# A change to a kernel

A Trainium2 kernel in Tile. Each change is traced through the code before it is run; then its result is given, and at the end why.

## The inputs

From the reference program:

~~~python
D_MODEL = 1024
BATCH = 1
SEQ = 256
DEPTH = 2
HEAD_DIM = 64
N_ATTN_HEADS = 8
N_KV_GROUPS = 2
GQA_RATIO = N_ATTN_HEADS // N_KV_GROUPS
ATTN_WIDTH = N_ATTN_HEADS * HEAD_DIM
N_MLP_GROUPS = 8
MLP_WIDTH = N_MLP_GROUPS * HEAD_DIM
MIX_WIDTH = ATTN_WIDTH + MLP_WIDTH
KV_WIDTH = N_KV_GROUPS * HEAD_DIM
N_BRANCH = 3
GATE_WIDTH = N_ATTN_HEADS * N_BRANCH
IN_SIZES = [ATTN_WIDTH] + [KV_WIDTH] * 6 + [GATE_WIDTH, MLP_WIDTH, MLP_WIDTH]
IN_WIDTH = ATTN_WIDTH + 6 * KV_WIDTH + GATE_WIDTH + 2 * MLP_WIDTH
ROT_DIM = HEAD_DIM // 4
ROPE_THETA = 500000.0
CMP_LEN = 32
CMP_STRIDE = 16
CMP_HIDDEN = 256
SEL_LEN = 64
N_SELECT = 16
WINDOW = 512
Q_BLOCK = 128
CHUNK = 128
D_FF = 2816
CONV_WIDTH = 3
PLE_DIM = 256
NORM_EPS = 1e-6
NEG = -1e30
FORCED = 1e9
kernel_name = "hybrid_nsa_gmlp_convffn_trunk"
_drawn_inputs = setup_inputs
def setup_inputs(seed: int = 0) -> dict:
    key = jax.random.key(seed)
    ks = jax.random.split(key, 32)
    L = DEPTH
    def nrm(k, shape, scale):
        return jax.random.normal(k, shape, dtype=jnp.float32) * scale
    def gain(k, shape):
        return 1.0 + nrm(k, shape, 0.05)
    return {
        "x": nrm(ks[0], (BATCH, SEQ, D_MODEL), 1.0),
        "p": nrm(ks[1], (DEPTH, BATCH, SEQ, PLE_DIM), 1.0),
        "pre_mix_g": gain(ks[2], (L, D_MODEL)),
        "w_in": nrm(ks[3], (L, D_MODEL, IN_WIDTH), D_MODEL ** -0.5),
        "cmp_pe": nrm(ks[4], (L, 2, CMP_LEN, HEAD_DIM), 0.1),
        "cmp_w1": nrm(ks[5], (L, 2, CMP_LEN * HEAD_DIM, CMP_HIDDEN), (CMP_LEN * HEAD_DIM) ** -0.5),
        "cmp_b1": nrm(ks[6], (L, 2, CMP_HIDDEN), 0.02),
        "cmp_w2": nrm(ks[7], (L, 2, CMP_HIDDEN, HEAD_DIM), CMP_HIDDEN ** -0.5),
        "cmp_b2": nrm(ks[8], (L, 2, HEAD_DIM), 0.02),
        "gmlp_ln_g": gain(ks[9], (L, MLP_WIDTH)),
        "gmlp_ln_b": nrm(ks[10], (L, MLP_WIDTH), 0.02),
        "gmlp_ws": nrm(ks[11], (L, N_MLP_GROUPS, CHUNK, CHUNK), 0.5 * CHUNK ** -0.5),
        "gmlp_bs": 1.0 + nrm(ks[12], (L, N_MLP_GROUPS, CHUNK), 0.1),
        "attn_out_g": gain(ks[13], (L, ATTN_WIDTH)),
        "mlp_out_g": gain(ks[14], (L, MLP_WIDTH)),
        "w_o": nrm(ks[15], (L, MIX_WIDTH, D_MODEL), MIX_WIDTH ** -0.5),
        "post_mix_g": gain(ks[16], (L, D_MODEL)),
        "pre_ffn_g": gain(ks[17], (L, D_MODEL)),
        "w_up": nrm(ks[18], (L, D_MODEL, 2 * D_FF), D_MODEL ** -0.5),
        "conv_w": nrm(ks[19], (L, CONV_WIDTH, 2 * D_FF), CONV_WIDTH ** -0.5),
        "conv_b": nrm(ks[20], (L, 2 * D_FF), 0.02),
        "w_down": nrm(ks[21], (L, D_FF, D_MODEL), D_FF ** -0.5),
        "post_ffn_g": gain(ks[22], (L, D_MODEL)),
        "ple_norm_g": gain(ks[23], (L, D_MODEL)),
        "w_ple_gate": nrm(ks[24], (L, D_MODEL, D_MODEL), D_MODEL ** -0.5),
        "w_ple_proj": nrm(ks[25], (L, PLE_DIM, D_MODEL), PLE_DIM ** -0.5),
    }
def setup_inputs(seed=0):
    import zlib
    import numpy as np
    out = dict(_drawn_inputs(seed))
    spreads = {}
    factors = {'cmp_b1': 3.416, 'gmlp_ln_g': 5.071, 'gmlp_ln_b': 23.874, 'ple_norm_g': 7.337}
    for name, (base, spread) in spreads.items():
        noise = np.random.default_rng([zlib.crc32(name.encode()), seed]).standard_normal(out[name].shape)
        drawn = base * np.exp(spread * noise) if base else spread * noise
        out[name] = __import__('jax').numpy.asarray(drawn.astype(out[name].dtype))
    for name, factor in factors.items():
        out[name] = (out[name] * factor).astype(out[name].dtype)
    return out
~~~

## The kernel

This version passes the check below. Parts that the changes do not touch are left out, as marked.

~~~python
from contextlib import ExitStack
import numpy as np
import concourse.bass as bass
import concourse.tile as tile
from concourse import mybir
from concourse._compat import with_exitstack
F32 = mybir.dt.float32
F32R = mybir.dt.float32r
BF = mybir.dt.bfloat16
AF = mybir.ActivationFunctionType
ALU = mybir.AluOpType
P = 128
L = 2
S = 256
D = 1024
NF = 22
EPS = 1e-6
NEG = -1e30
QCOLS = [h * 64 + d for j in range(4) for h in (j, j + 4) for d in range(64)]
HEADS = [h for j in range(4) for h in (j, j + 4)]
GCOLS = [h * 3 + b for b in range(3) for h in HEADS]
C_KV = list(range(512, 768)) + list(range(768, 896)) + list(range(1024, 1152))
C_Q = QCOLS
C_V = list(range(896, 1024)) + list(range(1152, 1280)) + [1280 + c for c in GCOLS]
C_U = list(range(1304, 1816))
C_G = list(range(1816, 2328))
PAR = {}
# ... lines 28 to 31 left out
NPAR = _o
NGAIN = 24
ROW = {}
_o = 0
for _n, _w in (("ln_g", 512), ("ln_b", 512), ("post_mix", 1024), ("pre_ffn", 1024), ("post_ffn", 1024)):
    ROW[_n] = (_o, _w)
    _o += _w
NROW = _o
CST = {}
_o = 0
for _n, _w in (("cos", 32), ("sin", 32), ("ccos", 16), ("csin", 16), ("mask", 256), ("cmask", 32),
               ("cones", 32), ("blk", 8), ("fold", 128), ("ident", 128)):
    CST[_n] = (_o, _w)
    _o += _w
NCST = _o
CHUNKS = []
CHUNKS += [(k, 2048) for k in (("KV", 0), ("KV", 1), ("Q", 0), ("Q", 1), ("G", 0), ("G", 1), ("w1", 0, 0), ("w1", 0, 1),
                               ("U", 0), ("U", 1), ("w1", 1, 0), ("w1", 1, 1))]
CHUNKS += [(("V", 0), 1120), (("V", 1), 1120)]
CHUNKS += [(("wo", i), 2048) for i in (2, 3, 0, 1)]
CHUNKS += [(("proj",), 2048)]
LAG = 7
TAIL = 3
FFN = []
_d = 0
for _f in range(NF):
    FFN.append(("up", _f))
    if _f >= LAG and (_f - LAG) % 2 == 1 and _d < 11 - TAIL:
        FFN.append(("down", _d))
        _d += 1
FFN += [("down", i) for i in range(_d, 11)]
CHUNKS += [(k, 2048) for k in FFN]
CHUNKS += [(("gate", n, i), 2048) for n in range(2) for i in range(2)]
NCH = len(CHUNKS)
CIDX = {c[0]: i for i, c in enumerate(CHUNKS)}
COFF = []
_o = 0
for _l in range(L):
    for _k, _w in CHUNKS:
        COFF.append(_o)
        _o += P * _w
WTOT = _o
HL_BUFS = 5
RAW_BUFS = 3
M_BUFS = 16
G_BUFS = 6
QX = 7
WU = 9
NUP = 0
XA = 3
TK = (0, 0, 0)
AX = (3, 0)
HK = (1, 2, 6, 8, 13)
EL, TL, VL = 1, 2, 3
EV = 4
FL = [1.0] * 20
@with_exitstack
def tile_trunk(ctx: ExitStack, tc: tile.TileContext, x, pT, wst, par, rows, wsT, cst, out):
    nc = tc.nc
    E = ctx.enter_context
    keep = E(tc.tile_pool(name="keep", bufs=1))
    rawp = E(tc.tile_pool(name="rawp", bufs=RAW_BUFS))
    hlp = E(tc.tile_pool(name="hlp", bufs=HL_BUFS))
    parp = E(tc.tile_pool(name="parp", bufs=2))
    mp = E(tc.tile_pool(name="mp", bufs=M_BUFS))
    gp = E(tc.tile_pool(name="gp", bufs=G_BUFS))
    x0p = E(tc.tile_pool(name="x0p", bufs=1))
    kp = E(tc.tile_pool(name="kp", bufs=1))
    x1p = E(tc.tile_pool(name="x1p", bufs=1))
    sm = E(tc.tile_pool(name="sm", bufs=16))
    psp = E(tc.tile_pool(name="psp", bufs=8, space=bass.MemoryType.PSUM))
    E(tc.manual_schedule())
    cnt = [0]
    def nm(s):
        cnt[0] += 1
        return f"{s}_{cnt[0]}"
    def m(cols=512, dt=F32):
        return mp.tile([P, cols], dt, tag="m", name=nm("m"))
    def grow():
        return gp.tile([P, 512], F32, tag="g", name=nm("g"))
    def ps():
        return psp.tile([P, 512], F32, tag="ps", name=nm("ps"))
    def small(c=1):
        return sm.tile([P, c], F32, tag=f"s{c}", name=nm("s"), bufs={1: 16, 2: 16, 6: 2, 8: 6}.get(c, 4 if c < 48 else 2))
    raws, hls = {}, {}
    st = {"dma": 0, "split": 0, "col": 0, "old": 0, "due": 0, "l": 0}
    finished = set()
    pend = []
    NT = L * NCH
    def emit_dma(parts=1):
        i = st["dma"]
        if i >= NT:
            return
        w = CHUNKS[i % NCH][1]
        r = rawp.tile([P, 2048], F32, tag="raw", name=nm("raw"))
        src = wst[COFF[i]:COFF[i] + P * w].rearrange("(p c) -> p c", p=P)
# ... lines 128 to 145 left out
    def split_high():
# ... lines 147 to 149 left out
        if a == 0:
            hls[i] = hlp.tile([P, 2, 2048], F32R, tag="hl", name=nm("hl"))
# ... lines 152 to 156 left out
        if b == w:
            st["col"] = 0
            st["split"] += 1
    def split_low():
        i, a, b, last, g = pend.pop(0)
        r, t = raws[i], hls[i]
        hi = t[:, 0, a:b].bitcast(F32)
        if g is None:
            nc.vector.tensor_tensor(t[:, 1, a:b], r[:, a:b], hi, op=ALU.subtract)
        else:
            nc.vector.scalar_tensor_tensor(t[:, 1, a:b], r[:, a:b], g, hi, op0=ALU.mult, op1=ALU.subtract)
        if last:
            raws.pop(i)
            emit_dma()
    def can_split():
        return st["split"] < NT and st["split"] - st["old"] < HL_BUFS
    def tick():
        st["due"] += 512
        while st["due"] > 0:
            if pend:
                split_low()
            if not can_split():
                st["due"] = 0
                return
            split_high()
            st["due"] -= pend[-1][2] - pend[-1][1]
    def wget(l, key, upto=2048):
        i = l * NCH + CIDX[key]
        while st["split"] < i or st["split"] == i and st["col"] < upto:
            assert can_split(), (key, st)
            split_high()
        while pend and (pend[0][0] < i or pend[0][0] == i and pend[0][1] < upto):
            split_low()
        return hls[i]
    def wdone(l, *keys):
        for key in keys:
            finished.add(l * NCH + CIDX[key])
        while st["old"] in finished:
            hls.pop(st["old"])
            st["old"] += 1
    h = keep.tile([P, 2, D], F32, name="h")
    cs = keep.tile([P, NCST], F32, name="cs")
    pts = {}
    def load_par(l):
        pts[l] = parp.tile([P, NPAR], F32, tag="par", name=nm("par"))
        nc.sync.dma_start(pts[l], par[l])
    def load_row(l, name):
        o, w = ROW[name]
        g = [grow() for _ in range(w // 512)]
        for i, v in enumerate(g):
            nc.sync.dma_start(v, rows[l, o + i * 512:o + (i + 1) * 512].partition_broadcast(P))
        return g
    o, w = CST["ident"]
    pts[0] = parp.tile([P, NPAR], F32, tag="par", name=nm("par"))
    nc.sync.dma_start(cs[:, o:o + w], cst[:, o:o + w])
    start_x = [(t, n) for t in range(2) for n in range(2)]
    raw0 = rawp.tile([P, 2048], F32, tag="raw", name=nm("raw"))
# ... lines 214 to 225 left out
    def C(n):
        o, w = CST[n]
        return cs[:, o:o + w]
    ident = C("ident")
    nhalf = keep.tile([P, 1], F32, name="nhalf")
    nc.vector.memset(nhalf, -0.5)
    junk = keep.tile([P, 512], BF, name="junk")
    sc = keep.tile([P, 2, 128], F32, name="sc")
    def new_x0():
        return x0p.tile([P, 2, 8, S], F32R, tag="x0", name=nm("X0"))
# ... lines 236 to 246 left out
    def rstd_of(ss, n):
# ... lines 248 to 254 left out
        return r
    def xpose(src, X, k0, t):
        b = ps()
        for c in range(4):
            nc.tensor.transpose(b[:, c * P:(c + 1) * P], src[:, c * P:(c + 1) * P], ident)
        bv = b.rearrange("p (k t) -> p k t", k=4)
        hi = X[:, 0, k0:k0 + 4, t * P:(t + 1) * P]
        nc.scalar.activation(hi, bv, AF.Copy)
        nc.vector.tensor_tensor(X[:, 1, k0:k0 + 4, t * P:(t + 1) * P], bv, hi.bitcast(F32), op=ALU.subtract)
# ... lines 264 to 274 left out
    def xpose2(y, X, t):
        for n in range(2):
            xpose(y[n], X, 4 * n, t)
    def hrow(t):
        return [h[:, t, n * 512:(n + 1) * 512] for n in range(2)]
    def post_update(t, banks, gb):
        ss = small(2)
        tmp = [m(), m()]
# ... lines 283 to 301 left out
    def G(n, i=None):
        o, w = PAR[n]
        return pts[st["l"] if i is None else i][:, o:o + w]
    wz = m(512, BF)
    nc.vector.memset(wz, 0.0)
    wb = ps()
    def warm_up(n):
        for _ in range(n):
            nc.tensor.matmul(wb, wz[:, 0:P], wz, start=True, stop=True)
    warm_up(WU)
    rs = [None, None]
    for l in range(L):
        st["l"] = l
        early = x1p.tile([P, 4, 1024], F32, tag="x1", name=nm("early"))
        kT = kp.tile([P, 2, 2, 528], F32R, tag="kt", name=nm("kT"))
        F = early[:, 0].rearrange("p (c t) -> p c t", c=4)
        def win(key, t, done, w=512, hooks={}):
            box = []
            def unit(k):
                if k == 0:
                    box.append(ps())
                c0 = (k % 4) * w
                W = wget(l, (key, k // 4), c0 + w)
                mm3(box[0][:, :w], X0, k, t, (W[:, 0, c0:c0 + w], W[:, 1, c0:c0 + w]), k == 0, k == 7)
                if k % 4 == 3 and t == 1:
                    wdone(l, (key, k // 4))
                if k == 7:
                    done(box.pop())
                if k in hooks:
                    hooks[k]()
            return [(w / 800.0, lambda k=k: unit(k)) for k in range(8)]
        todo = []
        due = [0.0, 0.0]
        def run(units, ticks=True):
            for c, u in units:
                u()
                due[1] += c if ticks else 0.0
                while due[1] >= 0.64:
                    due[1] -= 0.64
                    tick()
        def fill(c):
            due[0] += c
            while todo and due[0] > 0:
                due[0] -= todo[0][0]
                run([todo.pop(0)])
            due[0] = min(due[0], 0.0)
        def drain():
            fill(1e6)
            due[0] = 0.0
        def d4(z):
            return z.rearrange("p (n s d) -> p n s d", n=8, s=2)
        def heads_evac(z, t, o, n0):
            v = d4(z)
            nc.scalar.activation(v[:, :, 0, :], o.rearrange("p (n d) -> p n d", n=8), AF.Copy, scale=rs[t])
            rope(v[:, n0:, 0, :], 8 - n0, C("cos")[:, t * 16:(t + 1) * 16], C("sin")[:, t * 16:(t + 1) * 16])
            nc.vector.tensor_copy(v[:, :, 1, :], v[:, :, 0, :])
        def k_trans(t, z):
            b = ps()
            for c in range(4):
                trans(b[:, c * P:(c + 1) * P], z[:, c * P:(c + 1) * P])
            b2 = ps()
            for gi in range(2):
                for i, br in enumerate((0, 1) if t == 0 else (1, 0)):
                    c = 4 + br * 2 + gi
                    trans(b2[:, (gi * 2 + i) * P:(gi * 2 + i + 1) * P], z[:, c * P:(c + 1) * P])
            bv = b.rearrange("p (c t) -> p c t", c=4)
            nc.scalar.activation(F[0:64, :, t * P:(t + 1) * P], bv[0:64], AF.Copy)
            if t == 0:
                nc.scalar.activation(F[64:128, :, 0:127], bv[64:128, :, 1:128], AF.Copy)
            else:
                nc.scalar.activation(F[64:128, :, 127:255], bv[64:128], AF.Copy)
            o0 = 256 if t == 0 else 0
            b2v = b2.rearrange("p (g c) -> p g c", g=2)
            hi = kT[:, 0, :, o0:o0 + 256]
            nc.scalar.activation(hi, b2v, AF.Copy)
            nc.vector.tensor_tensor(kT[:, 1, :, o0:o0 + 256], b2v, hi.bitcast(F32), op=ALU.subtract)
        q2 = [None, None]
        def q_trans(t, z):
            q2[t] = [m(512, F32R), m(512, F32R)]
            bs = [ps(), ps()]
            for i in range(8):
                trans(bs[i // 4][:, (i % 4) * P:(i % 4 + 1) * P], z[:, i * P:(i + 1) * P])
            for half in range(2):
                qv = q2[t][half]
                nc.scalar.activation(qv, bs[half], AF.Copy)
                nc.vector.tensor_tensor(qv[64:128], bs[half][64:128], qv[64:128].bitcast(F32), op=ALU.subtract)
        zkv = [early[:, 1], early[:, 2]]
        zq = early[:, 3]
        kv = [win("KV", t, lambda o, t=t: heads_evac(zkv[t], t, o, 4)) for t in range(2)]
        if l == 0:
            def first(t, n):
                xpose(hrow(t)[n], X0, 4 * n, t)
            first(0, 0)
            first(0, 1)
            run(kv[0][0:2])
            first(1, 0)
            run(kv[1][0:2])
            run(kv[0][2:3] + kv[1][2:3])
            first(1, 1)
            run(kv[0][3:4] + kv[1][3:4])
            rs[0] = norm_stat(0)
            run(kv[0][4:5] + kv[1][4:5])
            rs[1] = norm_stat(1)
            for k in range(5, 8):
                run(kv[0][k:k + 1] + kv[1][k:k + 1])
        else:
            run(kv[0][:QX])
            xpose2(hrow(1), X0, 1)
            run(kv[0][QX:])
        ln = load_row(l, "ln_g") + load_row(l, "ln_b")
        ws = load_ws(l)
        if l == 0:
            run(win("Q", 0, lambda o: heads_evac(zq, 0, o, 0), hooks={2: lambda: k_trans(0, zkv[0]),
                                                                      5: lambda: k_trans(1, zkv[1])}))
        else:
            run(kv[1][:6])
            k_trans(0, zkv[0])
            run(kv[1][6:])
            run(win("Q", 0, lambda o: heads_evac(zq, 0, o, 0), hooks={5: lambda: k_trans(1, zkv[1])}))
        vn = [m(), m()]
        ug = [None, None]
        def gmlp_v(t, o):
            v = m()
            nc.scalar.activation(v, o, AF.Gelu_apprx_tanh, scale=rs[t])
            return v
        def gmlp_ln(t, v):
            bst = small(6)
            nc.vector.bn_stats(bst, v)
            mv = small(2)
            nc.vector.bn_aggr(mv, bst)
            ve = small()
            nc.vector.tensor_scalar(ve, mv[:, 1:2], EPS, None, op0=ALU.add)
            r = small()
            nc.gpsimd.tensor_tensor(r, ve, nhalf, op=ALU.pow)
            nc.vector.tensor_scalar(v, v, mv[:, 0:1], r, op0=ALU.subtract, op1=ALU.mult)
            nc.vector.tensor_tensor(v, v, ln[0], op=ALU.mult)
            for i in range(2):
                nc.vector.tensor_tensor(
                    vn[i].rearrange("p (g c d) -> p g c d", g=4, c=2)[:, :, t, :],
                    v[:, i * 256:(i + 1) * 256].rearrange("p (g d) -> p g d", g=4),
                    ln[1][:, i * 256:(i + 1) * 256].rearrange("p (g d) -> p g d", g=4), op=ALU.add)
        def gmlp_u(t, o):
            ug[t] = m()
            nc.scalar.activation(ug[t], o, AF.Gelu_apprx_tanh, scale=rs[t])
        Xc = [None, None]
        def cmp_x(kv):
            xf = m()
            pe = G("pe")[:, kv * 16:(kv + 1) * 16]
            Xc[kv] = [m(512, F32R), m(512, F32R)]
            xv = xf.rearrange("p (e g n) -> p e g n", e=16, g=2)
            nc.gpsimd.memset(xv[:, :, :, 15:16], 0.0)
            for half in range(2):
                src = F[:, 2 * kv:2 * kv + 2, 16 * half:16 * half + 240].rearrange(
                    "p g (n e two) -> p e g n two", e=8, two=2)[:, :, :, :, 0]
                pv = pe[:, half * 8:(half + 1) * 8].unsqueeze(2).unsqueeze(3).to_broadcast([P, 8, 2, 15])
                nc.vector.tensor_tensor(xv[:, half * 8:(half + 1) * 8, :, 0:15], src, pv, op=ALU.add)
            for half in range(2):
                v = Xc[kv][half].rearrange("p (e s c) -> p e s c", e=8, s=2)
                sv = xf[:, half * 256:(half + 1) * 256].rearrange("p (e c) -> p e c", e=8)
                nc.scalar.activation(v[:, :, 0, :], sv, AF.Copy)
                nc.vector.tensor_tensor(v[:, :, 1, :], sv, v[:, :, 0, :].bitcast(F32), op=ALU.subtract)
        yc = [None, None]
        def cmp_w1(kv):
            box = []
            def unit(j):
                if j == 0:
                    box.append(ps())
                o = box[0]
                for i in range(4 * j, 4 * j + 4):
                    W = wget(l, ("w1", kv, i // 8), (i % 8) * 256 + 256)
                    xs = Xc[kv][i // 8][:, (i % 8) * 64:(i % 8) * 64 + 64]
                    for s in range(2):
                        nc.tensor.matmul(o[0:64, 0:256], xs, W[:, s, (i % 8) * 256:(i % 8) * 256 + 256],
                                         start=(i == 0 and s == 0), stop=(i == 15 and s == 1))
                if j % 2 == 1:
                    wdone(l, ("w1", kv, j // 2))
                if j == 3:
                    yc[kv] = m()
                    nc.scalar.activation(yc[kv][0:64, 0:256], o[0:64, 0:256], AF.Copy)
                    box.pop()
            return [(0.86, lambda j=j: unit(j)) for j in range(4)]
        def cmp_hid(kv, y):
            o = ps()
            n = 32 if kv == 0 else 128
            hh = m()
            for c in range(2):
                nc.tensor.matmul(o[:, c * P:c * P + n], y[0:64, c * P:(c + 1) * P], C("fold")[0:64, 0:n],
                                 start=True, stop=True)
            for c in range(2):
                nc.scalar.activation(hh[:, c * P:c * P + n], o[:, c * P:c * P + n], AF.Gelu_apprx_tanh,
                                     bias=G("b1")[:, kv * 2 + c:kv * 2 + c + 1])
            return hh
        zv = [None, None]
        gates = small(48)
        def gate_of(t):
            return gates[:, t * 24:(t + 1) * 24]
        def v_evac(t, o):
            zv[t] = m()
            nc.scalar.activation(zv[t][:, 0:280], o[:, 0:280], AF.Copy, scale=rs[t])
            nc.scalar.activation(gate_of(t), zv[t][:, 256:280], AF.Tanh, scale=0.5)
            nc.gpsimd.tensor_scalar(gate_of(t), gate_of(t), 0.5, 0.5, op0=ALU.mult, op1=ALU.add)
        active = []
        def advance():
            for g in list(active):
                if next(g, 0) == 0:
                    active.remove(g)
        def advance_last():
            next(active[-1])
        def finish():
            while active:
                advance()
        def half_stat(src):
            ss = small(2)
            square_mean(src, ss[:, 0:1])
            r = rstd_of(ss, 1)
            yield 1
            nc.vector.tensor_scalar(src, src, r, None, op0=ALU.mult)
        scr = [None]
        A = [dict(sums=small(16)) for _ in range(2)]
        def att_S(t, hp):
            gi = hp % 2
            at = A[t]
            qq = q2[t][hp // 4][:, (hp % 4) * P:(hp % 4 + 1) * P]
            b = ps()
            if t == 0:
                sp = m()
                sx, p = sp[:, 0:256], sp[:, 256:512]
            else:
                if hp == 0:
                    scr[0] = x0p.tile([P, 8, 512], F32, tag="x0", name=nm("scr"))
                sx, p = scr[0][:, hp % 2], scr[0][:, 2 + hp % 3]
            mn = small(2)
            c0 = 256 if t == 0 else 0
            for i in range(2):
                nc.tensor.matmul(b[:, c0:512], qq, kT[:, i, gi, c0:512], start=(i == 0), stop=(i == 1))
            if t == 0:
                srcs = [b[:, 256:384], b[:, 384:512]]
                dst = [sx[:, 0:128], sx[:, 128:256]]
                msk = C("mask")[:, 0:128]
            else:
                win1 = b[:, 0:128]
                srcs = [b[:, 128:384].rearrange("p (b c) -> p b c", b=2),
                        bass.AP(tensor=win1.tensor, offset=win1.offset,
                                ap=[list(win1.ap[0]), [384, 2], [1, 128]])]
                dst = [sx[:, i * 256:(i + 1) * 256].rearrange("p (b c) -> p b c", b=2) for i in range(2)]
                msk = C("mask").rearrange("p (b c) -> p b c", b=2)
            for i in range(2):
                nc.vector.tensor_tensor_reduce(dst[i], srcs[i], msk, -0.125, 3e38, ALU.add, ALU.min,
                                               mn[:, i:i + 1])
            at["s", hp] = sx, mn, p
        def att_E(t, hp):
            at = A[t]
            sx, mn, p = at.pop(("s", hp))
            n = 128 if t == 0 else 256
            for i in range(2):
                nc.scalar.activation(p[:, i * n:(i + 1) * n], sx[:, i * n:(i + 1) * n], AF.Exp, scale=-1.0,
                                     bias=mn[:, i:i + 1], accum_out=at["sums"][:, i * 8 + hp:i * 8 + hp + 1])
            at["p", hp] = p
        def att_T(t, hp):
            at = A[t]
            p = at.pop(("p", hp))
            nb = 2 if t == 0 else 4
            b = ps()
            for i in range(nb):
                nc.tensor.transpose(b[:, i * P:(i + 1) * P], p[:, i * P:(i + 1) * P], ident)
            pT_ = m() if t == 0 else scr[0][:, 5 + hp % 2]
            if t == 0 or hp % 4 < EV:
                nc.scalar.activation(pT_[:, 0:nb * P], b[:, 0:nb * P], AF.Copy)
            else:
                nc.vector.tensor_copy(pT_[:, 0:nb * P], b[:, 0:nb * P])
            at["pt", hp] = pT_
        def att_V(t, hp):
            at = A[t]
            gi = hp % 2
            if hp % 4 == 0:
                at["ob"] = ps()
            ob = at["ob"]
            pT_ = at.pop(("pt", hp))
            for br in range(2):
                o = ob[:, br * 256 + (hp % 4) * 64:br * 256 + (hp % 4) * 64 + 64]
                c0 = br * 128 + gi * 64
                if t == 0:
                    nc.tensor.matmul(o, pT_[:, br * P:(br + 1) * P], zv[0][:, c0:c0 + 64], start=True, stop=True)
                else:
                    for i, kt in enumerate((1, 0)):
                        nc.tensor.matmul(o, pT_[:, (br * 2 + i) * P:(br * 2 + i + 1) * P], zv[kt][:, c0:c0 + 64],
                                         start=(i == 0), stop=(i == 1))
        def att_O(t, q0):
            at = A[t]
            ob = at.pop("ob")
            yield 1
            if q0 == 0:
                at["ao"] = m()
            cf = small(8)
            cv = cf.rearrange("p (b n) -> p b n", b=2)
            sums = at["sums"].rearrange("p (b n) -> p b n", b=2)[:, :, q0:q0 + 4]
            nc.vector.reciprocal(cv, sums)
            gt = gate_of(t).rearrange("p (b n) -> p b n", b=3)[:, 1:3, q0:q0 + 4]
            nc.vector.tensor_tensor(cv, cv, gt, op=ALU.mult)
            tmp = m() if t == 0 else scr[0][:, 7]
            nc.vector.tensor_tensor(tmp.rearrange("p (n d) -> p n d", n=8), ob.rearrange("p (n d) -> p n d", n=8),
                                    cf.unsqueeze(2).to_broadcast([P, 8, 64]), op=ALU.mult)
            nc.vector.tensor_tensor(at["ao"][:, q0 * 64:q0 * 64 + 256], tmp[:, 0:256], tmp[:, 256:512], op=ALU.add)
        def att_C(t):
            at = A[t]
            b = ps()
            for hp in range(8):
                qq = q2[t][hp // 4][:, (hp % 4) * P:(hp % 4 + 1) * P]
                nc.tensor.matmul(b[:, hp * 32:(hp + 1) * 32].rearrange("p (i n) -> p i n", i=2), qq,
                                 kT[:, :, hp % 2, 512:528], start=True, stop=True)
            sv = sc[:, t].rearrange("p (h n) -> p h n", h=8)
            bv = b[:, 0:256].rearrange("p (h i n) -> p h i n", h=8, i=2)
            nc.vector.tensor_tensor(sv, bv[:, :, 0], C("cmask")[:, t * 16:(t + 1) * 16].unsqueeze(1).to_broadcast(
                [P, 8, 16]), op=ALU.add)
            nc.vector.tensor_tensor(sv, sv, bv[:, :, 1], op=ALU.add)
        def att_cmp(t):
            at = A[t]
            s3 = sc[:, t].rearrange("p (h n) -> p h n", h=8)
            mx = small(8)
            nc.vector.tensor_reduce(mx, s3, axis=mybir.AxisListType.X, op=ALU.max)
            nc.vector.tensor_tensor(s3, s3, mx.unsqueeze(2).to_broadcast([P, 8, 16]), op=ALU.subtract)
            yield 1
            nc.scalar.activation(sc[:, t], sc[:, t], AF.Exp, scale=0.125)
            yield 1
            on = C("cones")[:, t * 16:(t + 1) * 16].unsqueeze(1).to_broadcast([P, 8, 16])
            nc.vector.tensor_tensor(s3, s3, on, op=ALU.mult)
            s8 = small(8)
            nc.vector.tensor_reduce(s8, s3, axis=mybir.AxisListType.X, op=ALU.add)
            nc.vector.tensor_scalar(s8, s8, 1e-30, None, op0=ALU.max)
            c8 = small(8)
            nc.vector.reciprocal(c8, s8)
            nc.vector.tensor_tensor(c8, c8, gate_of(t)[:, 0:8], op=ALU.mult)
            nc.vector.tensor_tensor(s3, s3, c8.unsqueeze(2).to_broadcast([P, 8, 16]), op=ALU.mult)
            yield 1
            b = ps()
            nc.tensor.transpose(b[:, 0:P], sc[:, t], ident)
            at["pc"] = m()
            nc.vector.tensor_copy(at["pc"][:, 0:P], b[:, 0:P])
        def att_out(t):
            at = A[t]
            oc = ps()
            nc.tensor.matmul(oc, at["pc"][:, 0:P], vbd[0], start=True, stop=True)
            nc.vector.tensor_tensor(at["ao"], at["ao"], oc, op=ALU.add)
            yield 1
            yield from half_stat(at["ao"])
            yield 1
            xpose(at.pop("ao"), X1, 0, t)
            at.clear()
        mixo = {}
        def wo_unit(t, k, n):
            if t not in mixo:
                mixo[t] = [ps(), ps()]
            c0 = (k % 2) * 1024 + n * 512
            W = wget(l, ("wo", k // 2), c0 + 512)
            mm3(mixo[t][n], X1, k, t, (W[:, 0, c0:c0 + 512], W[:, 1, c0:c0 + 512]), k == 4, k == 3)
        def steps(hooks, early_s):
            seq = [(t, hp) for t in range(2) for hp in range(8)]
            for i in range(16 + VL):
                if early_s <= i < 16:
                    att_S(*seq[i])
                if 0 <= i - EL < 16:
                    att_E(*seq[i - EL])
                if 0 <= i - TL < 16:
                    att_T(*seq[i - TL])
                advance()
                if i in hooks:
                    hooks[i]()
                fill(FL[i])
                if 0 <= i - VL < 16:
                    t, hp = seq[i - VL]
                    att_V(t, hp)
                    if hp % 4 == 3:
                        active.append(att_O(t, hp - 3))
                        advance_last()
        kc = [None]
        def cmp_k(hid):
            kc[0] = m()
            v = kc[0]
            oc = ps()
            for c in range(2):
                nc.tensor.matmul(oc[0:32, 0:64], hid[:, c * P:c * P + 32], G("w2")[:, c * 64:(c + 1) * 64],
                                 start=(c == 0), stop=(c == 1))
            nc.vector.tensor_tensor(v[0:32, 0:64], oc[0:32, 0:64], G("b2")[0:32, 0:64], op=ALU.add)
            rope(v[0:32, 0:64].rearrange("p (n d) -> p n d", n=1), 1, C("ccos")[0:32], C("csin")[0:32], p=32)
            nc.vector.tensor_copy(v[0:32, 64:128], v[0:32, 0:64])
        def cmp_kT():
            oc = ps()
            trans(oc[:, 0:32], kc[0][0:32, 0:128])
            ocv = oc[:, 0:32].rearrange("p (g n) -> p g n", g=2)
            nc.scalar.activation(kT[:, 0, :, 512:528], ocv, AF.Copy)
            nc.vector.tensor_tensor(kT[:, 1, :, 512:528], ocv, kT[:, 0, :, 512:528].bitcast(F32), op=ALU.subtract)
        vbd = [None]
        def cmp_v(hid):
            oc = ps()
            for c in range(2):
                nc.tensor.matmul(oc[:, 0:64], hid[:, c * P:(c + 1) * P], G("w2")[:, 128 + c * 64:128 + (c + 1) * 64],
                                 start=(c == 0), stop=(c == 1))
            vc = m()
            nc.vector.tensor_tensor(vc[:, 0:64], oc[:, 0:64], G("b2")[:, 64:128], op=ALU.add)
            vbd[0] = m()
            nc.vector.tensor_tensor(vbd[0].rearrange("p (b d) -> p b d", b=8),
                                    vc[:, 0:64].unsqueeze(1).to_broadcast([P, 8, 64]),
                                    C("blk").unsqueeze(2).to_broadcast([P, 8, 64]), op=ALU.mult)
        gv = [None, None]
        hid = [None, None]
        def put(d, i, v):
            d[i] = v
        run(win("Q", 1, lambda o: heads_evac(zq, 1, o, 0), hooks={3: lambda: q_trans(0, zq)}))
        run(win("G", 0, lambda o: put(gv, 0, gmlp_v(0, o)), hooks={3: lambda: q_trans(1, zq)}))
        run(win("G", 1, lambda o: put(gv, 1, gmlp_v(1, o)), hooks={1: lambda: cmp_x(0)}))
        run(cmp_w1(0))
        run(win("U", 0, lambda o: gmlp_u(0, o),
                hooks={0: lambda: cmp_x(1), 1: lambda: put(hid, 0, cmp_hid(0, yc[0])), 3: lambda: gmlp_ln(0, gv[0]),
                       5: lambda: cmp_k(hid[0]), 6: lambda: gmlp_ln(1, gv[1])}))
        run(cmp_w1(1))
        run(win("U", 1, lambda o: gmlp_u(1, o),
                hooks={0: lambda: cmp_kT(), 1: lambda: put(hid, 1, cmp_hid(1, yc[1])), 3: lambda: att_C(0),
                       4: lambda: cmp_v(hid[1]), 5: lambda: (att_C(1), att_S(0, 0)), 6: lambda: att_S(0, 1)}))
        mixb = [None, None]
        def mixing():
            for i in range(2):
                mixb[i] = ps()
                for gg in range(4):
                    nc.tensor.matmul(mixb[i][:, gg * P:(gg + 1) * P], ws[i][:, gg * P:(gg + 1) * P],
                                     vn[i][:, gg * P:(gg + 1) * P], start=True, stop=True)
        def mixed(t):
            for i in range(2):
                ov = mixb[i].rearrange("p (g c d) -> p g c d", g=4, c=2)
                bs = G("bs")[:, i * 4:(i + 1) * 4].unsqueeze(2).to_broadcast([P, 4, 64])
                dst = mlp[t][:, i * 256:(i + 1) * 256].rearrange("p (g d) -> p g d", g=4)
                mx = m()[:, 0:256].rearrange("p (g d) -> p g d", g=4)
                nc.vector.tensor_tensor(mx, ov[:, :, t, :], bs, op=ALU.add)
                nc.vector.tensor_tensor(dst, mx, dst, op=ALU.mult)
            yield 1
            yield from half_stat(mlp[t])
            yield 1
            if t == 1:
                gpost.extend(load_row(l, "post_mix"))
                gffn.extend(load_row(l, "pre_ffn"))
            xpose(mlp[t], X1, 4, t)
            todo.extend(w_o(t, 4))
        pp = {}
        ppt = []
        pf = grow()
        nc.sync.dma_start(pf, pT[l])
        ph, pl = m(512, F32R), m(512, F32R)
        def p_split():
            nc.scalar.activation(ph, pf, AF.Copy)
            nc.vector.tensor_tensor(pl, pf, ph.bitcast(F32), op=ALU.subtract)
        def proj(t, n):
            W = wget(l, ("proj",))
            o = ps()
            for k in range(2):
                xh = ph[:, k * 256 + t * P:k * 256 + (t + 1) * P]
                xl = pl[:, k * 256 + t * P:k * 256 + (t + 1) * P]
                c0 = k * 1024 + n * 512
# ... lines 758 to 761 left out
            if not ppt:
                ppt.append(kp.tile([P, 4, 512], F32, tag="kt", name=nm("pp")))
            pp[t, n] = ppt[0][:, t * 2 + n]
            nc.scalar.activation(pp[t, n], o, AF.Copy, scale=0.5)
            if (t, n) == (1, 1):
                wdone(l, ("proj",))
        mlp = ug
        X1 = x1p.tile([P, 2, 8, S], F32R, tag="x1", name=nm("X1"))
        todo += win("V", 0, lambda o: v_evac(0, o), 280)
        todo += win("V", 1, lambda o: v_evac(1, o), 280)
        def w_o(t, k0, outer=False, hooks={}):
            def unit(k, n):
                wo_unit(t, k, n)
                if t == 1 and k % 2 == 1 and n == 1:
                    wdone(l, ("wo", k // 2))
                if (k, n) in hooks:
                    hooks[k, n]()
            kn = [(k, n) for k in range(k0, k0 + 4) for n in range(2)]
            if outer:
                kn.sort(key=lambda v: v[1])
            return [(0.64, lambda k=k, n=n: unit(k, n)) for k, n in kn]
        gpost, gffn = [], []
        steps({0: mixing, HK[0]: lambda: active.append(mixed(0)), HK[1]: lambda: active.append(mixed(1)),
               HK[2]: lambda: active.append(att_cmp(0)), HK[3]: lambda: active.append(att_cmp(1)),
               HK[4]: lambda: active.append(att_out(0))}, 2)
        finish()
        p_split()
        active.append(att_out(1))
        for _ in range(3):
            advance()
        drain()
        def mix_update(t):
            post_update(t, mixo[t], gpost)
            r = norm_stat(t)
            y = [m(), m()]
            for n in range(2):
                nc.vector.scalar_tensor_tensor(y[n], h[:, t, n * 512:(n + 1) * 512], r, gffn[n],
                                               op0=ALU.mult, op1=ALU.mult)
            return y
        run(w_o(0, 0, hooks={AX: advance}), TK[0])
        ya = mix_update(0)
        X0 = new_x0()
        run(w_o(1, 0, True, hooks={(XA, 1): lambda: xpose2(ya, X0, 0)}), TK[1])
        yb = mix_update(1)
        for t in range(2):
            for n in range(2):
                proj(t, n)
                if TK[2]:
                    tick()
                    tick()
        gT = {}
        cw = G("conv_w")
        cb = G("conv_b")
        def up_mm(f, o, t0, t1):
            W = wget(l, ("up", f))
            for s in range(2):
                ov = o[:, s * 256 + t0 * P:s * 256 + t1 * P]
                for k in range(8):
                    c0 = k * 256 + s * 128
                    hi, lo = W[:, 0, c0:c0 + 128], W[:, 1, c0:c0 + 128]
                    xh, xl = X0[:, 0, k, t0 * P:t1 * P], X0[:, 1, k, t0 * P:t1 * P]
                    nc.tensor.matmul(ov, hi, xh, start=(k == 0), stop=False)
                    nc.tensor.matmul(ov, hi, xl, start=False, stop=False)
                    nc.tensor.matmul(ov, lo, xh, start=False, stop=(k == 7))
                    if k % 2 == 1 and (t1 - t0 == 2 or k % 4 == 3):
                        tick()
            if t1 == 2:
                wdone(l, ("up", f))
        def up(f, o=None):
            if o is None:
                o = ps()
                up_mm(f, o, 0, 2)
            c = m()
            for s in range(2):
                ci = s * NF + f
                nc.scalar.activation(c[:, s * 256:(s + 1) * 256], o[:, s * 256:(s + 1) * 256], AF.Identity,
                                     bias=cb[:, ci:ci + 1], scale=cw[:, 88 + ci:88 + ci + 1])
            for s in range(2):
                ci = s * NF + f
                cv = c[:, s * 256:(s + 1) * 256]
                ov = o[:, s * 256:(s + 1) * 256]
                nc.vector.scalar_tensor_tensor(cv[:, 1:256], ov[:, 0:255], cw[:, 44 + ci:45 + ci], cv[:, 1:256],
                                               op0=ALU.mult, op1=ALU.add)
                nc.vector.scalar_tensor_tensor(cv[:, 2:256], ov[:, 0:254], cw[:, ci:ci + 1], cv[:, 2:256],
                                               op0=ALU.mult, op1=ALU.add)
                if s == 0:
                    sl = m()
                    nc.scalar.activation(sl[:, 0:256], cv, AF.Silu)
            nc.vector.tensor_tensor(c[:, 256:512], c[:, 256:512], sl[:, 0:256], op=ALU.mult)
            gt = m(512, F32R)
            nc.scalar.activation(gt[:, 0:256], c[:, 256:512], AF.Copy)
            nc.vector.tensor_tensor(gt[:, 256:512], c[:, 256:512], gt[:, 0:256].bitcast(F32), op=ALU.subtract)
            gT[f] = gt
        fo = [[ps(), ps()] for _ in range(2)]
        def down_unit(f, t, n):
            W = wget(l, ("down", f // 2))
            xh = gT[f][:, t * P:(t + 1) * P]
            xl = gT[f][:, 256 + t * P:256 + (t + 1) * P]
            c0 = (f % 2) * 1024 + n * 512
            hi, lo = W[:, 0, c0:c0 + 512], W[:, 1, c0:c0 + 512]
            nc.tensor.matmul(fo[t][n], xh, hi, start=(f == 0), stop=False)
            nc.tensor.matmul(fo[t][n], xh, lo, start=False, stop=False)
            nc.tensor.matmul(fo[t][n], xl, hi, start=False, stop=(f == NF - 1))
        T0 = 11 - TAIL
        uo = [ps() for _ in range(NUP)]
        for f in range(NUP):
            up_mm(f, uo[f], 0, 1)
        xpose2(yb, X0, 1)
        for f in range(NUP):
            up_mm(f, uo[f], 1, 2)
            up(f, uo[f])
        for kind, i in FFN:
            if kind == "up":
                if i >= NUP:
                    up(i)
                if i == NF - 6:
                    gpost = load_row(l, "post_ffn")
                    if l + 1 < L:
                        load_par(l + 1)
            elif i < T0:
                for t in range(2):
# ... lines 883 to 903 left out
        def gate(t, n, hooks={}):
            o = ps()
            for c in range(2):
                W = wget(l, ("gate", n, c))
# ... lines 908 to 924 left out
        gate(0, 1, hooks={3: lambda: xpose2(hrow(1), X1, 1)})
# ... lines 926 to 928 left out
        gate(1, 1, hooks={1: lambda: xpose2(hrow(0), X0, 0)} if l + 1 < L else {})
# ... lines 930 to 936 left out
def _constants():
    c = np.zeros((P, NCST), np.float32)
    def put(n, a):
        o, w = CST[n]
        c[:a.shape[0], o:o + w] = a
# ... lines 942 to 985 left out
def _layout(inputs):
# ... lines 987 to 992 left out
    par = np.zeros((L, P, NPAR), np.float32)
    def put(l, n, v):
        o, w = PAR[n]
        par[l, :, o:o + w] = v
# ... lines 997 to 1012 left out
def kernel(**inputs):
# ... lines 1014 to 1017 left out
    for name, a in _layout(inputs).items():
        arrays[f"in_{name}_dram"] = a
        args.append(nc.dram_tensor(f"in_{name}_dram", a.shape, mybir.dt.from_np(a.dtype), kind="ExternalInput").ap())
    args.append(nc.dram_tensor("out_0_dram", (S, D), F32, kind="ExternalOutput").ap())
# ... lines 1022 to 1026 left out
~~~

## The check

Each version is built for the chip and then run in the instruction-level simulator with its race detector on. The run must end, and the outputs must be finite and agree with the reference within bounds. A version can fail by a data race, a semaphore race, a deadlock, NaN or inf, wrong values, a read of memory that it has not written, or a refusal by the build. The simulator fills memory that was never written with NaN and refuses most reads of bytes that still belong to an earlier tile. Tile gives a tile its slot at its first write; tiles of one tag take their slots in the order in which the code first writes them, while other ready work may be reordered; a deadlock over slots is found when the kernel is built.

## Change 1, to the kernel above

~~~diff
--- before.py
+++ after.py
@@ -45,9 +45,9 @@
     _o += _w
 NCST = _o
 CHUNKS = []
-CHUNKS += [(k, 2048) for k in (("KV", 0), ("KV", 1), ("Q", 0), ("Q", 1), ("G", 0), ("G", 1), ("w1", 0, 0), ("w1", 0, 1),
-                               ("U", 0), ("U", 1), ("w1", 1, 0), ("w1", 1, 1))]
+CHUNKS += [(k, 2048) for k in (("KV", 0), ("KV", 1), ("Q", 0), ("Q", 1))]
 CHUNKS += [(("V", 0), 1120), (("V", 1), 1120)]
+CHUNKS += [(k, 2048) for k in (("w1", 0, 0), ("w1", 0, 1), ("G", 0), ("G", 1), ("w1", 1, 0), ("w1", 1, 1), ("U", 0), ("U", 1))]
 CHUNKS += [(("wo", i), 2048) for i in (2, 3, 0, 1)]
 CHUNKS += [(("proj",), 2048)]
 LAG = 7
@@ -76,15 +76,16 @@
 M_BUFS = 16
 G_BUFS = 6
 QX = 7
+TQ = [512, 450, 512, 650]
 WU = 9
-NUP = 0
 XA = 3
 TK = (0, 0, 0)
 AX = (3, 0)
-HK = (1, 2, 6, 8, 13)
 EL, TL, VL = 1, 2, 3
 EV = 4
-FL = [1.0] * 20
+FA = [2.8] * 11
+FB = [1.5] * 11
+HB = (1, 2, 3)
 @with_exitstack
 def tile_trunk(ctx: ExitStack, tc: tile.TileContext, x, pT, wst, par, rows, wsT, cst, out):
     nc = tc.nc
@@ -114,7 +115,7 @@
     def small(c=1):
         return sm.tile([P, c], F32, tag=f"s{c}", name=nm("s"), bufs={1: 16, 2: 16, 6: 2, 8: 6}.get(c, 4 if c < 48 else 2))
     raws, hls = {}, {}
-    st = {"dma": 0, "split": 0, "col": 0, "old": 0, "due": 0, "l": 0}
+    st = {"dma": 0, "split": 0, "col": 0, "old": 0, "due": 0, "l": 0, "ph": 0}
     finished = set()
     pend = []
     NT = L * NCH
@@ -171,7 +172,7 @@
     def can_split():
         return st["split"] < NT and st["split"] - st["old"] < HL_BUFS
     def tick():
-        st["due"] += 512
+        st["due"] += TQ[st["ph"]]
         while st["due"] > 0:
             if pend:
                 split_low()
@@ -312,6 +313,7 @@
     rs = [None, None]
     for l in range(L):
         st["l"] = l
+        st["ph"] = 0
         early = x1p.tile([P, 4, 1024], F32, tag="x1", name=nm("early"))
         kT = kp.tile([P, 2, 2, 528], F32R, tag="kt", name=nm("kT"))
         F = early[:, 0].rearrange("p (c t) -> p c t", c=4)
@@ -392,6 +394,8 @@
             def first(t, n):
                 xpose(hrow(t)[n], X0, 4 * n, t)
             first(0, 0)
+            split_high()
+            split_low()
             first(0, 1)
             run(kv[0][0:2])
             first(1, 0)
@@ -418,6 +422,10 @@
             k_trans(0, zkv[0])
             run(kv[1][6:])
             run(win("Q", 0, lambda o: heads_evac(zq, 0, o, 0), hooks={5: lambda: k_trans(1, zkv[1])}))
+        gv = [None, None]
+        hid = [None, None]
+        def put(d, i, v):
+            d[i] = v
         vn = [m(), m()]
         ug = [None, None]
         def gmlp_v(t, o):
@@ -461,7 +469,7 @@
                 nc.scalar.activation(v[:, :, 0, :], sv, AF.Copy)
                 nc.vector.tensor_tensor(v[:, :, 1, :], sv, v[:, :, 0, :].bitcast(F32), op=ALU.subtract)
         yc = [None, None]
-        def cmp_w1(kv):
+        def cmp_w1(kv, hooks={}):
             box = []
             def unit(j):
                 if j == 0:
@@ -479,6 +487,8 @@
                     yc[kv] = m()
                     nc.scalar.activation(yc[kv][0:64, 0:256], o[0:64, 0:256], AF.Copy)
                     box.pop()
+                if j in hooks:
+                    hooks[j]()
             return [(0.86, lambda j=j: unit(j)) for j in range(4)]
         def cmp_hid(kv, y):
             o = ps()
@@ -518,14 +528,15 @@
             nc.vector.tensor_scalar(src, src, r, None, op0=ALU.mult)
         scr = [None]
         A = [dict(sums=small(16)) for _ in range(2)]
+        def s0(i, w=256):
+            return early[:, 1:4].rearrange("p a c -> p (a c)")[:, i * 256:i * 256 + w]
         def att_S(t, hp):
             gi = hp % 2
             at = A[t]
             qq = q2[t][hp // 4][:, (hp % 4) * P:(hp % 4 + 1) * P]
             b = ps()
             if t == 0:
-                sp = m()
-                sx, p = sp[:, 0:256], sp[:, 256:512]
+                sx, p = s0(hp % 2), s0(2 + hp % 3)
             else:
                 if hp == 0:
                     scr[0] = x0p.tile([P, 8, 512], F32, tag="x0", name=nm("scr"))
@@ -564,11 +575,8 @@
             b = ps()
             for i in range(nb):
                 nc.tensor.transpose(b[:, i * P:(i + 1) * P], p[:, i * P:(i + 1) * P], ident)
-            pT_ = m() if t == 0 else scr[0][:, 5 + hp % 2]
-            if t == 0 or hp % 4 < EV:
-                nc.scalar.activation(pT_[:, 0:nb * P], b[:, 0:nb * P], AF.Copy)
-            else:
-                nc.vector.tensor_copy(pT_[:, 0:nb * P], b[:, 0:nb * P])
+            pT_ = s0(5 + hp % 2) if t == 0 else scr[0][:, 5 + hp % 2]
+            nc.scalar.activation(pT_[:, 0:nb * P], b[:, 0:nb * P], AF.Copy)
             at["pt", hp] = pT_
         def att_V(t, hp):
             at = A[t]
@@ -598,7 +606,7 @@
             nc.vector.reciprocal(cv, sums)
             gt = gate_of(t).rearrange("p (b n) -> p b n", b=3)[:, 1:3, q0:q0 + 4]
             nc.vector.tensor_tensor(cv, cv, gt, op=ALU.mult)
-            tmp = m() if t == 0 else scr[0][:, 7]
+            tmp = s0(8, 512) if t == 0 else scr[0][:, 7]
             nc.vector.tensor_tensor(tmp.rearrange("p (n d) -> p n d", n=8), ob.rearrange("p (n d) -> p n d", n=8),
                                     cf.unsqueeze(2).to_broadcast([P, 8, 64]), op=ALU.mult)
             nc.vector.tensor_tensor(at["ao"][:, q0 * 64:q0 * 64 + 256], tmp[:, 0:256], tmp[:, 256:512], op=ALU.add)
@@ -654,21 +662,20 @@
             c0 = (k % 2) * 1024 + n * 512
             W = wget(l, ("wo", k // 2), c0 + 512)
             mm3(mixo[t][n], X1, k, t, (W[:, 0, c0:c0 + 512], W[:, 1, c0:c0 + 512]), k == 4, k == 3)
-        def steps(hooks, early_s):
-            seq = [(t, hp) for t in range(2) for hp in range(8)]
-            for i in range(16 + VL):
-                if early_s <= i < 16:
-                    att_S(*seq[i])
-                if 0 <= i - EL < 16:
-                    att_E(*seq[i - EL])
-                if 0 <= i - TL < 16:
-                    att_T(*seq[i - TL])
+        def steps(t, fl, hooks):
+            for i in range(8 + VL):
+                if i < 8:
+                    att_S(t, i)
+                if 0 <= i - EL < 8:
+                    att_E(t, i - EL)
+                if 0 <= i - TL < 8:
+                    att_T(t, i - TL)
                 advance()
                 if i in hooks:
                     hooks[i]()
-                fill(FL[i])
-                if 0 <= i - VL < 16:
-                    t, hp = seq[i - VL]
+                fill(fl[i])
+                if 0 <= i - VL < 8:
+                    hp = i - VL
                     att_V(t, hp)
                     if hp % 4 == 3:
                         active.append(att_O(t, hp - 3))
@@ -706,17 +713,6 @@
         hid = [None, None]
         def put(d, i, v):
             d[i] = v
-        run(win("Q", 1, lambda o: heads_evac(zq, 1, o, 0), hooks={3: lambda: q_trans(0, zq)}))
-        run(win("G", 0, lambda o: put(gv, 0, gmlp_v(0, o)), hooks={3: lambda: q_trans(1, zq)}))
-        run(win("G", 1, lambda o: put(gv, 1, gmlp_v(1, o)), hooks={1: lambda: cmp_x(0)}))
-        run(cmp_w1(0))
-        run(win("U", 0, lambda o: gmlp_u(0, o),
-                hooks={0: lambda: cmp_x(1), 1: lambda: put(hid, 0, cmp_hid(0, yc[0])), 3: lambda: gmlp_ln(0, gv[0]),
-                       5: lambda: cmp_k(hid[0]), 6: lambda: gmlp_ln(1, gv[1])}))
-        run(cmp_w1(1))
-        run(win("U", 1, lambda o: gmlp_u(1, o),
-                hooks={0: lambda: cmp_kT(), 1: lambda: put(hid, 1, cmp_hid(1, yc[1])), 3: lambda: att_C(0),
-                       4: lambda: cmp_v(hid[1]), 5: lambda: (att_C(1), att_S(0, 0)), 6: lambda: att_S(0, 1)}))
         mixb = [None, None]
         def mixing():
             for i in range(2):
@@ -735,11 +731,6 @@
             yield 1
             yield from half_stat(mlp[t])
             yield 1
-            if t == 1:
-                gpost.extend(load_row(l, "post_mix"))
-                gffn.extend(load_row(l, "pre_ffn"))
-            xpose(mlp[t], X1, 4, t)
-            todo.extend(w_o(t, 4))
         pp = {}
         ppt = []
         pf = grow()
@@ -766,9 +757,6 @@
             if (t, n) == (1, 1):
                 wdone(l, ("proj",))
         mlp = ug
-        X1 = x1p.tile([P, 2, 8, S], F32R, tag="x1", name=nm("X1"))
-        todo += win("V", 0, lambda o: v_evac(0, o), 280)
-        todo += win("V", 1, lambda o: v_evac(1, o), 280)
         def w_o(t, k0, outer=False, hooks={}):
             def unit(k, n):
                 wo_unit(t, k, n)
@@ -780,16 +768,43 @@
             if outer:
                 kn.sort(key=lambda v: v[1])
             return [(0.64, lambda k=k, n=n: unit(k, n)) for k, n in kn]
-        gpost, gffn = [], []
-        steps({0: mixing, HK[0]: lambda: active.append(mixed(0)), HK[1]: lambda: active.append(mixed(1)),
-               HK[2]: lambda: active.append(att_cmp(0)), HK[3]: lambda: active.append(att_cmp(1)),
-               HK[4]: lambda: active.append(att_out(0))}, 2)
+        st["ph"] = 1
+        run(win("Q", 1, lambda o: heads_evac(zq, 1, o, 0), hooks={3: lambda: q_trans(0, zq)}))
+        todo += win("V", 0, lambda o: v_evac(0, o), 280, hooks={3: lambda: q_trans(1, zq)})
+        todo += win("V", 1, lambda o: v_evac(1, o), 280, hooks={2: lambda: cmp_x(0)})
+        todo += cmp_w1(0)
+        todo += win("G", 0, lambda o: put(gv, 0, gmlp_v(0, o)),
+                    hooks={1: lambda: put(hid, 0, cmp_hid(0, yc[0])), 5: lambda: cmp_k(hid[0])})
+        todo += win("G", 1, lambda o: put(gv, 1, gmlp_v(1, o)),
+                    hooks={0: lambda: cmp_kT(), 2: lambda: cmp_x(1), 4: lambda: gmlp_ln(0, gv[0])})
+        todo += cmp_w1(1, hooks={0: lambda: att_C(0), 2: lambda: att_C(1)})
+        todo += win("U", 0, lambda o: gmlp_u(0, o),
+                    hooks={0: lambda: gmlp_ln(1, gv[1]), 1: lambda: put(hid, 1, cmp_hid(1, yc[1])),
+                           2: lambda: active.append(att_cmp(0)), 4: lambda: cmp_v(hid[1]), 6: mixing})
+        todo += win("U", 1, lambda o: gmlp_u(1, o), hooks={1: lambda: active.append(mixed(0)),
+                                                           4: lambda: active.append(att_cmp(1))})
+        steps(0, FA, {})
+        drain()
         finish()
+        st["ph"] = 2
+        X1 = x1p.tile([P, 2, 8, S], F32R, tag="x1", name=nm("X1"))
+        active.append(mixed(1))
         p_split()
+        gpost = load_row(l, "post_mix")
+        gffn = load_row(l, "pre_ffn")
+        def wo_fill(t):
+            xpose(mlp[t], X1, 4, t)
+            todo.extend(w_o(t, 4))
+        def att_0():
+            yield from att_out(0)
+            todo.extend(w_o(0, 0))
+        steps(1, FB, {HB[0]: lambda: wo_fill(0), HB[1]: lambda: active.append(att_0()), HB[2]: lambda: wo_fill(1)})
+        finish()
         active.append(att_out(1))
         for _ in range(3):
             advance()
         drain()
+        finish()
         def mix_update(t):
             post_update(t, mixo[t], gpost)
             r = norm_stat(t)
@@ -798,7 +813,6 @@
                 nc.vector.scalar_tensor_tensor(y[n], h[:, t, n * 512:(n + 1) * 512], r, gffn[n],
                                                op0=ALU.mult, op1=ALU.mult)
             return y
-        run(w_o(0, 0, hooks={AX: advance}), TK[0])
         ya = mix_update(0)
         X0 = new_x0()
         run(w_o(1, 0, True, hooks={(XA, 1): lambda: xpose2(ya, X0, 0)}), TK[1])
@@ -809,6 +823,7 @@
                 if TK[2]:
                     tick()
                     tick()
+        st["ph"] = 3
         gT = {}
         cw = G("conv_w")
         cb = G("conv_b")
@@ -863,17 +878,10 @@
             nc.tensor.matmul(fo[t][n], xh, lo, start=False, stop=False)
             nc.tensor.matmul(fo[t][n], xl, hi, start=False, stop=(f == NF - 1))
         T0 = 11 - TAIL
-        uo = [ps() for _ in range(NUP)]
-        for f in range(NUP):
-            up_mm(f, uo[f], 0, 1)
         xpose2(yb, X0, 1)
-        for f in range(NUP):
-            up_mm(f, uo[f], 1, 2)
-            up(f, uo[f])
         for kind, i in FFN:
             if kind == "up":
-                if i >= NUP:
-                    up(i)
+                up(i)
                 if i == NF - 6:
                     gpost = load_row(l, "post_ffn")
                     if l + 1 < L:
~~~

### Trace

1. The diff, hunk by hunk.
 - `CHUNKS`: order becomes KV, Q, V, w1(0), G, w1(1), U; `COFF` and `CIDX` follow.
 - Constants: `TQ`, `FA`, `FB`, `HB` are added; `NUP`, `HK`, `FL` go.
 - `st["ph"]` picks the tick budget.
 - An early `split_high`/`split_low` pair between `first(0, 0)` and `first(0, 1)`.
 - `gv`, `hid`, `put` are defined earlier as well.
 - `cmp_w1` takes hooks.
 - `s0` views `early[:, 1:4]`; `sx`, `p`, `pT_`, `tmp` of t=0 leave tag `m`. `att_T` always evacuates on ScalarE.
 - `steps(t, fl, hooks)` handles one t.
 - The runs of G, w1, U move into `todo`, behind V.
 - `mixed` loses its tail; `X1` is allocated later; `wo_fill` and `att_0` are new.
 - The pre-run of `up` goes.

2. Is weight use still in chunk order? `wget` splits forward and asserts `st["split"] - st["old"] < HL_BUFS`. Use order is KV, Q (t=0, t=1), V (t=0, t=1), w1(0), G, w1(1), U. Each key's `wdone` falls in its t=1 pass, or at odd j for w1. Two chunks are held at a time, so at most two of five `hl` slots are pinned. For wo, `todo` gets w_o(0,4), w_o(1,4), then w_o(0,0), which is chunks 2, 3, 0, 1, with 2 and 3 released by t=1. The final `w_o(1, 0, True, ...)` sorts by n and releases 0 and 1 at n=1. In order, and the assert is safe.

3. The early split: does it disturb bookkeeping? `split_high` handles chunk 0 from `st["col"]`, and `split_low` pops the one pending entry. `wget` resumes at `st["col"]`. The rest of `split_high` is left out; the printed invariants hold.

4. Does `fill` produce operands before use? Costs per unit are 0.35 (V), 0.86 (w1), 0.64 (G, U).
 - i=0: 2.8 runs V0's eight units (the last digit may add a ninth). `zv[0]` exists; its first reader, `att_V(0,0)`, is at i=3.
 - i=1: V1. i=2: w1(0) entirely, ending at -0.64.
 - i=3, i=4: four units of G0 each. i=5: G1 k=0..4. i=6: G1 k=5..7 and w1(1) j=0.
 - i=7: j=1..3. i=8: U0 k=0..3. i=9: U0 k=4..7 and U1 k=0. i=10: U1 k=1..4; `drain()` runs the rest.
 The hooks chain correctly: `cmp_x(0)` in V1 before w1(0); `cmp_hid(0)` after `yc[0]`; `cmp_k` at G0 k=5, `cmp_kT` at G1 k=0, `att_C(0)` at w1(1) j=0. `gmlp_ln(0)` and `gmlp_ln(1)` precede `mixing` at U0 k=6. `cmp_v` at U0 k=4 sets `vbd` before any `att_out`. `put` and `gv` are rebound before these lambdas are built, so the double definition is harmless.

5. Do the `s0` views collide? Columns of the 3072-wide view: `sx` 0..511, `p` 512..1279, `pT_` 1280..1791, `tmp` 2048..2559. They are disjoint. `zkv[0]` is 0..1023, `zkv[1]` is 1024..2047, `zq` is 2048..3071. `k_trans(0)` and `k_trans(1)` finish in the Q 0 window at the latest. `q_trans(1, zq)` runs at V0 k=3, i=0; `tmp` is first written at i=7, when `advance` resumes `att_O(0, 0)`. `F` is `early[:, 0]`, outside the view, and its last reader, `cmp_x(1)`, is at G1 k=2. Reuse at hp%2 and hp%3 is inside one tile, so accesses to the same bytes are ordered as dependencies. Closed.

6. Is `X1` taken over `early` too soon (tag `x1`, one slot)? All writers and readers through `s0` belong to t=0 and end with `finish()`, which precedes the tile call. `att_out(0)` uses `ao` and `pc`, both tag `m`. The first write to `X1` is `xpose(mlp[0], ...)` at steps(1), i=1. Similarly `scr` (tag `x0`) is first written in `att_S(1, 0)`, after `drain()` has emitted every window reading `X0`. Closed.

7. Generators. `mixed(0)` is appended in U1 and completed by `finish()` before `wo_fill(0)`. `mixed(1)` is advanced at i=0 (product), i=1 (statistic), i=2 (scaling). `wo_fill(1)` is a hook at i=3, after scaling. `att_0` is appended at i=2, advanced at 3, 4, 5, and at 6 writes `X1` k=0..3 and then appends w_o(0,0), so no unit reads `X1` before its transpose. The accumulation starts at k=4 and stops at k=3 in that order. `drain()` then empties `todo`, the last `finish()` transposes `ao` of t=1, and `mix_update(0)` follows.

8. Does tag `m` exceed 16? By first write to last read: `q2` at most 4, `zv` 2, then at G1 `vn` 2, `Xc[1]` 2, `gv[1]` 1, `ao` 1 and `yc[1]` 1 make at most 13. In steps(1): `q2[1]` 2, `zv` 2, `vbd`, `ao` of t=0, `pc` 2, `ug` 2, `ph`/`pl` 2, `ao` of t=1 make 13, plus a short `mx`. Fits 16.

9. PSUM, 8 slots: in steps(0) at most `ob` 1, a window box 1, `mixb` 2 and two transients. In steps(1): `mixo` 4, `ob` 1, transients; `mixb` is last read by `mixed(1)` at i=0, before the first wo unit. Under 8. The Trainium skill's PSUM page says a `first_mm` clears bits over its whole bank and quadrants. Each group in a window's bank is finished in turn, and `mixo` banks hold one group each, so no open sum is cleared.

10. Tag `g`, six slots: is `pf = grow()` now stuck? Its DMA is now emitted before `gmlp_ln` reads `ln`, since those calls moved into `todo`. Printed holders then are `ln` 4 and `pf` 1, which is 5. `load_ws` is left out; if its two tiles came from this tag, the count would be 7 and the sync queue could stall ahead of weights, whose queue is in the omitted part of `emit_dma`. That cannot be settled here. Later: `pf` 1, `gpost` 2, `gffn` 2 make 5, after `ln` is dead.

11. Remaining edits: the always-ScalarE copy writes fp32 from PSUM to SBUF, which that engine may do. `gpost` is bound before `mix_update` reads it. The removed `up` pre-run had zero trips with `NUP = 0`.

12. Weighing. No printed line yields a fault. The riskiest new access is `s0` over `zq`, closed by `q_trans(1, zq)` at V0 k=3 preceding `tmp` at i=7. The residual doubt is a slot cycle on tag `g` through `pf`, resting on unseen lines. The forecast is a pass, with a deadlock as the alternative.

Verdict before the run: it passes the check (chance of passing: 62 in 100).

### Result

The version passed the check.

## Why change 1 passed

A near version read memory that it had not written, or went out of bounds:

~~~text
RuntimeError: Attempt to read data for sbuf tensor X1_178_1065 (id: 134) accessed memory that's potentially conflicting with
  - early_8_130 (line 317, id: 17)
~~~

From that version to this one:

~~~diff
--- before.py
+++ after.py
@@ -805,4 +805,5 @@
             advance()
         drain()
+        finish()
         def mix_update(t):
             post_update(t, mixo[t], gpost)
~~~

The place that could most easily break is the last transpose into `X1`. `att_out(1)` pauses three times: after adding `oc`, inside `half_stat` after the statistic, and after scaling. The loop `for _ in range(3):` with `advance()` takes it only to the third pause, so `xpose(at.pop("ao"), X1, 0, t)` needs a fourth. In the kernel before the change that came from `run(w_o(0, 0, hooks={AX: advance}), TK[0])`. The change moves `w_o(0, 0)` into `att_0` and drops that hook. `drain()` only runs `todo` and never advances `active`. The added `finish()` after it supplies the fourth advance, so `X1[:, :, 0:4, 128:256]` is written before `run(w_o(1, 0, True, ...` reads it.

The near version lacks only that `finish()`. There the units of `w_o(1, 0)` read k=0..3 of t=1 of `X1` unwritten. Tag `x1` has one slot, so those bytes still belong to `early`, which is the pair the message names. That these units are the reader is likely, since the message names no instruction. The rule, that most reads of an earlier tile's bytes are refused, comes from the check's description and the message; the missing write comes from the code.

On a chip. No chip run of this version is shown, and a pass in the simulator leaves that open.

The trace in hindsight. The deciding point is in step 7: "the last `finish()` transposes `ao` of t=1". Step 12 ranks `s0` over `zq` as riskiest instead.

Step 8 is false in two places. "then at G1": `ao` and `yc[1]` are first written at i=7, during w1(1), when both tiles of `q2[0]` have been read for the last time, so fewer than 13 are held there. For steps(1), "`ao` of t=1 make 13": it appears at i=7, after `ao` of t=0, its `pc` and `ug` are spent; the early peak is 12 plus `mx`.

Step 9, "Under 8": at i=6 `mixo` 4, `ob` 1 and three transients (`att_S`, `att_T`, `xpose`) can reach 8, which just fits.

Step 10 miscounts in "`ln` 4": `load_row` makes one tile per 512 columns, and `ln_g` and `ln_b` are 512 wide each, so `ln` holds 2 slots. With `pf` that is 3, and two tiles of `load_ws` from this tag would make 5, not 7, which fits in six. What is left of the doubt about tag `g` rests on the left-out `load_ws`, and the pass settles it, since the version builds. Step 3 also leaned on left-out lines of `split_high`.

To carry over. When a change moves work that carried a generator's `advance` hook, count that generator's yields against the advances left, and check that its final write into a reused slot is emitted before the first read.
